# A change to a kernel

A Trainium2 kernel in raw Bass. Each change is traced through the code before it is run; then its result is given, and at the end why.

## The inputs

From the reference program:

~~~python
D_MODEL = 1024
BATCH = 1
SEQ = 256
DEPTH = 2
BRANCH_WIDTH = 512
N_BRANCHES = 3
SWA_Q_HEADS = 8
SWA_KV_HEADS = 2
SWA_GROUP = SWA_Q_HEADS // SWA_KV_HEADS
SWA_HEAD_DIM = BRANCH_WIDTH // SWA_Q_HEADS
WINDOW = 128
N_BUCKETS = 32
MAX_DISTANCE = 128
CONV_CHANNELS = BRANCH_WIDTH
CONV_WIDTH = 31
MLA_HEADS = 8
MLA_Q_RANK = 256
MLA_KV_RANK = 128
MLA_NOPE_DIM = 64
MLA_ROPE_DIM = 32
MLA_V_DIM = BRANCH_WIDTH // MLA_HEADS
ROPE_THETA = 10000.0
Q_BLOCK = 128
D_FF = 4 * D_MODEL
EPS = 1e-6
NEG_INF = -1e30
IN_SPLIT_SIZES = (
    SWA_Q_HEADS * SWA_HEAD_DIM,
    SWA_KV_HEADS * SWA_HEAD_DIM,
    SWA_KV_HEADS * SWA_HEAD_DIM,
    2 * CONV_CHANNELS,
    MLA_Q_RANK,
    MLA_KV_RANK,
    MLA_ROPE_DIM,
    N_BRANCHES * D_MODEL,
)
IN_COLS = sum(IN_SPLIT_SIZES)
IN_SPLIT_POINTS = tuple(sum(IN_SPLIT_SIZES[: i + 1]) for i in range(len(IN_SPLIT_SIZES) - 1))
GRID_W = 64
CTX_LEN = 256
RET_HEADS = 4
RET_DK = 128
RET_DV = 128
RET_CHUNK = 128
NA_HEADS = 8
def setup_inputs(seed=0):
    out = dict(first_inputs(seed))
    for name, value in second_inputs(seed + 1).items():
        if name != "x":
            out[name + "_2"] = value
    return out
def setup_inputs(seed=0):
    import zlib
    import numpy as np
    out = dict(_drawn_inputs(seed))
    spreads = {}
    factors = {'swa_sinks': 7.705,
     'g_q_norm': 8.0,
     'g_kv_norm': 4.817,
     'b_dw': 2.871,
     'b_conv_ln': 5.753,
     'ctx_2': 3.421,
     'b_mod_2': 5.042,
     'ab_log_decay_2': 28.64,
     'ab_rpb_2': 64.0,
     'pool_scale_2': 5.812,
     'moe_b_r1_2': 40.706,
     'moe_b_r2_2': 46.406}
    for name, (base, spread) in spreads.items():
        noise = np.random.default_rng([zlib.crc32(name.encode()), seed]).standard_normal(out[name].shape)
        drawn = base * np.exp(spread * noise) if base else spread * noise
        out[name] = jnp.asarray(drawn.astype(out[name].dtype))
    for name, factor in factors.items():
        out[name] = (out[name] * factor).astype(out[name].dtype)
    return out
~~~

## The kernel

This version passes the check below. Parts that the changes do not touch are left out, as marked.

~~~python
from contextlib import ExitStack
import numpy as np
import concourse.bass as bass
from concourse import mybir
F32 = mybir.dt.float32
F32R = mybir.dt.float32r
I32 = mybir.dt.int32
ALU = mybir.AluOpType
ACT = mybir.ActivationFunctionType
AX = mybir.AxisListType
P = 128
T = 256
D = 1024
KT = D // P
# ... lines 15 to 26 left out
EXPERTS, GROUPS, PER_GROUP = 32, 4, 8
RET = 4
GRID = 64
# ... lines 30 to 33 left out
MOD_CHUNKS = 12
# ... lines 35 to 61 left out
GROUP_OF = 4
TURNS = EXPERTS // GROUP_OF
SLOTS = 64
MAX_ROUNDS = T // SLOTS
# ... lines 66 to 74 left out
    at, out = 0, {}
# ... lines 76 to 79 left out
PARAM, N_PARAM = columns([
    ("g_final", KT), ("g_mix", 2 * KT), ("g_mlp", 2 * KT), ("g_q", 2 * 2), ("g_kv", 2),
    ("w_dw", 2 * CT * TAPS), ("b_dw", 2 * CT), ("g_conv", 2 * CT), ("b_conv", 2 * CT),
    ("cond", KT * 2), ("b_mod", 2 * 48), ("ln_g", 4 * KT), ("ln_b", 4 * KT), ("pool_scale", KT),
    ("sinks", 2 * HEADS), ("rel_bias", N_BUCKETS * HEADS), ("log_decay", 2 * RET),
    ("b_router", 2 * 36), ("w_router", 2 * KT * 36)])
CONST, N_CONST = columns([
    ("ident", P), ("ones", P), ("mask_cur", P), ("mask_prev", P), ("lower", P),
    ("swap64", P), ("before", P), ("slot_no", SLOTS), ("full", MAX_ROUNDS), ("na_mask", GRID), ("rope_freq", 1), ("rope_sign", 1), ("sum4", 2 * MOD_CHUNKS), ("left_f", 2), ("left_b", 2),
    ("rank4", 2 * GROUPS), ("rank8", 2 * PER_GROUP)])
CONST2, N_CONST2 = columns([
    ("dist_f", 384), ("dist_b", 384), ("diag", 384), ("dec_f", T), ("dec_b", T),
    ("axial_cos", T), ("axial_sin", T)])
def bucket_thresholds():
    n = np.arange(0, 4096)
    nf = np.maximum(n, 16).astype(np.float32)
    large = 16 + (np.log(nf / np.float32(16)) / np.float32(np.log(8.0)) * np.float32(16)).astype(np.int32)
    b = np.where(n < 16, n, np.minimum(large, 31))
    return [int(np.argmax(b >= k)) for k in range(1, N_BUCKETS)]
def shape_constants():
    p = np.arange(P)
    c = np.zeros((P, N_CONST), np.float32)
    def put(name, v):
        a, b = CONST[name]
        c[:, a:b] = v
    put("ident", np.eye(P))
    put("ones", 1.0)
    put("mask_cur", np.where(p[None, :] <= p[:, None], 0.0, NEG))
    put("mask_prev", np.where(p[None, :] > p[:, None], 0.0, NEG))
    put("lower", p[None, :] <= p[:, None])
    put("before", p[:, None] < p[None, :])
    put("slot_no", np.arange(SLOTS)[None, :])
    put("full", SLOTS * np.arange(MAX_ROUNDS)[None, :])
    put("swap64", (p[:, None] + 64) % P == p[None, :])
    qc, kc = (p % GRID)[:, None], np.arange(GRID)[None, :]
    w0 = np.clip(qc - 8, 0, GRID - 16)
    put("na_mask", np.where((kc >= w0) & (kc < w0 + 16), 0.0, NEG))
    freq = np.exp(np.float32(-np.log(10000.0)) * np.arange(16, dtype=np.float32) / np.float32(16))
    put("rope_freq", freq[p % 16][:, None])
    put("rope_sign", np.where(p % 32 < 16, -1.0, 1.0)[:, None])
    token = p[:, None] + P * np.arange(2)[None, :]
    put("sum4", p[:, None] % 32 == np.arange(2 * MOD_CHUNKS)[None, :])
    put("left_f", T - 1 - token)
    put("left_b", token)
    put("rank4", np.tile(np.arange(GROUPS, 0, -1), 2)[None, :])
    put("rank8", np.tile(np.arange(PER_GROUP, 0, -1), 2)[None, :])
# ... lines 126 to 142 left out
    band = np.zeros((P, 4, 2, T), np.float32)
# ... lines 144 to 150 left out
class Signals:
    def __init__(self, nc, stack, counted):
        self.nc, self.stack, self.counted = nc, stack, counted
        self.sems, self.count, self.at = {}, {}, {}
        self.engine, self.owner = None, {}
    def sem(self, kind):
        if kind not in self.sems:
            self.sems[kind] = self.stack.enter_context(self.nc.semaphore(kind))
        return self.sems[kind]
    def give(self, ins, kind, *key):
        assert self.owner.setdefault(kind, self.engine) == self.engine, f"{kind}: one engine raises a semaphore"
        self.count[kind] = self.count.get(kind, 0) + 1
        if key:
            self.at[(kind, *key)] = (kind, self.count[kind])
        ins.then_inc(self.sem(kind), 1)
        return self.count[kind]
    def note(self, event, kind, value):
        self.at[event] = (kind, value)
    def of(self, *event):
        if self.counted:
            return self.counted[event]
        return self.at.get(event, ("not_counted_yet", 1))
    def wait(self, eng, *event):
        kind, value = self.of(*event)
        eng.wait_ge(self.sem(kind), value)
    def value(self, *event):
        kind, value = self.of(*event)
        assert kind == event[0] or not self.counted, f"{event}: raised as {kind}"
        return value
    def base(self, kind, value=None):
# ... lines 181 to 183 left out
def two_blocks_kernel(nc, stream, experts, tokens, ctx_tokens, params, consts, consts2, pool_band, positions,
                      na_bias, out, counted):
    stack = ExitStack()
    with stack:
        def sb(name, shape, dt=F32):
            return stack.enter_context(nc.sbuf_tensor(name, shape, dt))
        S = Signals(nc, stack, counted)
# ... lines 191 to 202 left out
        stat = sb("stat", [P, 2, 512])
        small = sb("small", [P, 384])
        par = sb("par", [P, N_PARAM])
        con = sb("con", [P, N_CONST])
        pos_i = sb("pos_i", [P, T + 2], I32)
        norm_cols = sb("norm_cols", [P, 3, 4 * KT])
        banks = [stack.enter_context(nc.psum_tensor(f"bank{i}", [P, 512], F32)) for i in range(4)]
        sums = [stack.enter_context(nc.psum_tensor(f"sums{i}", [P, 512], F32)) for i in range(4)]
        def prm(name, i=0, n=1):
            a = PARAM[name][0] + i
            return par[:, a:a + n]
        def cst(name, i=0, n=None):
            a, b = CONST[name]
            return con[:, a + i:(b if n is None else a + i + n)]
        ident, ones = cst("ident"), cst("ones")
# ... lines 218 to 236 left out
        PL = carve(arena, [("band", 8, T), ("rows", 4, 2 * T)])
# ... lines 238 to 249 left out
        M, MS = carve(wide, m_spec), carve(split["wide"], m_spec)
        m2_spec = [("place", 2, GROUP_OF * SLOTS), ("weighted", 2, GROUP_OF * 2 * SLOTS), ("y_low", 512)]
        M2, M2S = (carve(v.rearrange("p a b -> p (a b)"), m2_spec) for v in (scratch, split["scratch"]))
        rows_low = split["smax"][:, 2:6, :]
# ... lines 254 to 258 left out
        weight_of = smax[:, 0, 0:64].rearrange("p (t e) -> p t e", t=2)
        member = smax[:, 0, 64:128].rearrange("p (t e) -> p t e", t=2)
        rank = smax[:, 0, 128:192].rearrange("p (t e) -> p t e", t=2)
        rounds_i = sb("rounds", [P, 2], I32)
# ... lines 263 to 265 left out
        def rounds_of(eng, i):
            S.wait(eng, "rounds", i)
            return eng.value_load(rounds_i[0:1, 0:1], min_val=1, max_val=MAX_ROUNDS)
# ... lines 269 to 293 left out
        def open_bank(pe, *fill):
            b = fills["n"] % 4
            last = fills["free"][b]
            if last is not None:
                S.wait(pe, "read", *last)
            S.note(("bank", *fill), "bank", b)
            fills["free"][b] = fill
            fills["n"] += 1
            return banks[b]
        def open_side(pe, *fill):
            b = side_fills["n"] % 4
            last = side_fills["free"][b]
            if last is not None:
                S.wait(pe, "read", *last)
# ... lines 308 to 310 left out
            return sums[b]
        def filled(ins, *fill):
            S.give(ins, "filled", *fill)
        def take(eng, *fill):
            S.wait(eng, "filled", *fill)
            return bank_of(*fill)
        def read(kind, value, *fill):
            S.note(("read", *fill), kind, value)
        @block.sync
        def _(sp):
            S.engine = "sync"
            def load_chunk(n, frees=None):
# ... lines 323 to 329 stand in the diff
                    for q in range(EXPERT_CHUNKS * GROUP_OF):
                        e, t = q // EXPERT_CHUNKS, q % EXPERT_CHUNKS
                        if t == 1 and not (first and e < 2):
                            continue
                        if first and i and q == EXPERT_RING - 1:
                            S.wait(sp, "chunk_used", C_POOL)
                        if not first or e >= 2:
                            sp.wait_ge(S.sem(f"moe{i}_{FREED_BY[t]}"), it * 4 + (e - 1))
                        n = i * EXPERTS * EXPERT_CHUNKS + q
                        src = experts[bass.ds(turn_no * 12 + n, 1), :, :].rearrange("a p c -> p (a c)")
                        sp.dma_start(expert_slots[q % EXPERT_RING], src)\
                          .then_inc(S.sem(f"moe{i}_landed{q % EXPERT_RING}"), 16)
                if i == 0:
                    S.wait(sp, "chunk_used", C_POOL - 1)
# ... lines 344 to 346 left out
                S.wait(sp, "rounds", i)
# ... lines 348 to 352 left out
            sp.dma_start(con[:, :], consts).then_inc(S.sem("consts_landed"), 16)
            sp.dma_start(x[:, :, :], tokens).then_inc(S.sem("tokens_landed"), 16)
            sp.dma_start(par[:, :], params).then_inc(S.sem("params_landed"), 16)
            n = 0
            while n < N_CHUNKS:
# ... lines 358 to 360 left out
                if mlp:
                    kind, done = S.of("mlp_done_base", mlp[0])
                    with sp.Fori(0, MLP_CHUNKS // 4 - 1) as i:
                        for j in range(4):
                            sp.wait_ge(S.sem("mlp_chunk_done"), i * 4 + (done + j + 1))
# ... lines 366 to 373 left out
            for b in range(4):
                h_pair_ready(sp, 1, 1, b)
                sp.dma_start(out[:, 2 * b:2 * b + 2, :], x[:, 2 * b:2 * b + 2, :]).then_inc(S.sem("stored"), 16)
            sp.wait_ge(S.sem("stored"), 4 * 16)
        @block.gpsimd
        def _(pool):
# ... lines 380 to 389 left out
            pool.dma_start(PL["band"], pool_band.rearrange("p (a b) -> p a b", a=8)).then_inc(S.sem("band_landed"), 16)
        @block.tensor
        def _(pe):
# ... lines 393 to 398 left out
            def product(dst, terms, first=True):
                for i, (a, b) in enumerate(terms):
                    mm = pe.matmul(dst, a, b, start=(first and i == 0), stop=(i == len(terms) - 1))
                return mm
# ... lines 403 to 416 left out
            def transposed(dst, src):
                return pe.transpose(dst, src, ident)
# ... lines 419 to 496 left out
            def open_attended(l, pair):
                b = 1 + 2 * (pair % 2)
                if pair >= 2:
                    S.wait(pe, "read", "y", l, pair - 2)
# ... lines 501 to 527 left out
            def to_model(src, chunk_at, wait_for, *fill):
                for i in range(4):
# ... lines 530 to 535 left out
                    bank = open_bank(pe, *fill, i)
                    for j in range(2):
                        c = (column_pair_from + j) * P
                        mm = product(bank[:, j * T:(j + 1) * T], [(w[:, k, c:c + P], src(k)) for k in range(KT)])
                    filled(mm, *fill, i)
                    used_with(n, *S.at[("filled", *fill, i)])
            def zero_sums(*read_by):
                if read_by:
# ... lines 544 to 550 stand in the diff
                for b in range(4):
                    if fills["free"][b] is not None:
                        S.wait(pe, "read", *fills["free"][b])
            def mlp(l):
                n0 = chunk_mlp(l)
                banks_free()
                fb, rb, db = S.base("filled"), S.of("mlp_hidden_base", l)[1], S.base("mlp_chunk_done")
                S.note(("mlp_filled_base", l), "filled", fb)
                S.note(("mlp_done_base", l), "mlp_chunk_done", db)
                lb = S.of("mlp_low_base", l)[1]
                def three(dst, w_hi, w_lo, v_hi, v_lo, start, stop):
                    pe.matmul(dst, w_hi, v_hi, start=start, stop=False, skip_group_check=True)
# ... lines 563 to 575 left out
                    mm.then_inc(S.sem("filled"), 1)
# ... lines 577 to 793 left out
            def na_weigh(u):
# ... lines 795 to 798 left out
                if u == 0:
                    for b in range(2):
                        S.wait(pe, "read", *side_fills["free"][b])
# ... lines 802 to 811 left out
            def out_half(c, half, buf):
                n = C_ABOUT + c
                hi, lo = ab_weights(n, half, buf)
                for i in range(2):
                    if c == 0:
                        bank = sums[2 + i]
                        if half == 0:
                            S.wait(pe, "read", *side_fills["free"][2 + i])
# ... lines 820 to 845 left out
            def layer_norm_sums(i, s):
                bank = open_bank(pe, "sum", "post", i, s)
                for b in range(4):
                    pe.wait_ge(S.sem("added"), S.value("added", i, s, b))
# ... lines 850 to 852 left out
                bank = open_bank(pe, "sum2", "post", i, s)
                for b in range(4):
                    pe.wait_ge(S.sem("post_squares"), S.value("post_squares", i, s, b))
                    for k in (2 * b, 2 * b + 1):
# ... lines 857 to 885 stand in the diff
                    ins.then_inc(S.sem(f"moe{i}_{kind}"), 1)
                def landed(it, q):
                    raised(f"landed{q % EXPERT_RING}", it, 16 * (q // EXPERT_RING + 1), 32)
                    return expert_slots[q % EXPERT_RING]
                def gather(buf, j, bank):
                    for a in range(2):
                        k = 2 * j + a
                        c = (k % 4) * P
                        mm = product(bank[:, a * T:(a + 1) * T],
                                     [(MS["by_token"][:, t, k * P:(k + 1) * P], place_split[buf][:, t, :]) for t in range(2)]
                                     + [(rows_low[:, 2 * t + k // 4, c:c + P], place_split[buf][:, t, :]) for t in range(2)])
                    give(mm, "gather_done")
# ... lines 898 to 909 left out
                def turn(it, e, buf):
                    raised("hidden", it, e + 1, 4)
                    for j in range(2):
                        transposed(banks[1][:, j * P:(j + 1) * P], M["hidden"][:, j * P:(j + 1) * P])
                    for t in range(2):
                        mm = transposed(banks[1][:, T + t * P:T + (t + 1) * P],
                                        weighted_at[buf][:, t, 2 * e * SLOTS:2 * (e + 1) * SLOTS])
                    give(mm, "turn_done")
                def down(it, e):
                    raised("turned", it, e + 1, 4)
                    w = landed(it, 3 * e + 2).rearrange("p (k c) -> p k c", k=4)
                    for k in range(4):
                        at = (k % 2) * P + (k // 2) * 64
                        for half in range(2):
# ... lines 924 to 936 stand in the diff
                        if not last:
                            if e == 0:
                                raised("placed", it, 2, 1)
                            raised("gather_kept", it, 4 + e, 4)
                            gather(1 - buf, e, banks[3])
                        turn(it, e, buf)
                        raised("y_kept", it, e + 1, 4)
                        spread((e + 1) % 2)
                        down(it, e)
                rounds = rounds_of(pe, i)
# ... lines 947 to 963 stand in the diff
            moe(0)
            layer_norm_sums(0, 1)
            w = chunk(C_POOL)[:, 0:2048].rearrange("p (g k c) -> p g k c", g=4, k=2)
            def pool_rows(g):
                h_pair_ready(pe, 0, 1, g)
                bank = open_bank(pe, "pool_rows", g)
                for t in range(2):
                    mm = product(bank[:, t * T:(t + 1) * T],
                                 [(h[:, 2 * g + k, t * P:(t + 1) * P], w[:, g, k, :]) for k in range(2)])
                filled(mm, "pool_rows", g)
            def pool_band_of(g):
# ... lines 975 to 982 stand in the diff
            pool_rows(1)
            pool_band_of(0)
            pool_rows(2)
            pool_band_of(1)
# ... lines 987 to 991 left out
            moe(1)
            layer_norm_sums(1, 1)
        @block.scalar
        def _(act):
# ... lines 996 to 1016 left out
            def copy_mod(l):
                S.wait(act, "mod_product", l, MOD_CHUNKS - 1)
# ... lines 1019 to 1032 left out
            def turned(l, u, n):
# ... lines 1034 to 1048 left out
            def block_1(l):
# ... lines 1050 to 1109 left out
                def high(i, j, part):
                    slot = (n0 + j) % RING
                    act.wait_ge(S.sem(f"slot_landed{slot}"), i * 16 + 16 * ((n0 + j) // RING + 1))
                    if j or not isinstance(i, int) or i:
                        act.wait_ge(S.sem("filled" if part == 0 else "mlp_chunk_done"),
                                    i * 4 + ((fb if part == 0 else db) + j - 1))
                    act.activation(HI[("up", "down")[part]][:, j % 2, :], ring[:, slot, 2048 * part:2048 * part + 2048],
                                   ACT.Copy).then_inc(S.sem("mlp_high"), 1)
                def step(i, last=False):
                    for j in range(4):
# ... lines 1120 to 1122 left out
                        act.wait_ge(S.sem("filled"), i * 4 + (fb + j + 1))
                        act.wait_ge(S.sem("mlp_hidden"), i * 4 + (hb + j - 1))
                        act.activation(hid[:, j % 2, :], banks[j][:, :], ACT.Relu).then_inc(S.sem("relued"), 1)
# ... lines 1126 to 1224 left out
            for u in range(16 + 3):
# ... lines 1226 to 1231 left out
                if 2 <= u < 18:
                    turned("na", u - 2, 512)
                if u == 4:
                    ab_high(C_ABOUT + 1, 0, 0, (C_ABOUT, 0))
                if u >= 3 and (u - 3) % 4 == 3:
                    pair = (u - 3) // 4
                    S.wait(act, "filled", "y", "na", pair)
                    S.give(act.activation(Y_HIGH[:, 4 + pair, :], sums[pair % 2][:, T * (pair // 2):T * (pair // 2) + T], ACT.Copy),
# ... lines 1240 to 1254 stand in the diff
                    src = experts[bass.ds(turn_no * 12 + n, 1), :, :].rearrange("a p c -> p (a c)")
                    act.dma_start(expert_slots[q % EXPERT_RING], src)\
                       .then_inc(S.sem(f"moe{i}_landed{q % EXPERT_RING}"), 16)
                def turn(it, g, last=False):
                    for e in range(GROUP_OF):
                        act.wait_ge(S.sem(f"moe{i}_up_done"), it * 4 + (e + 1))
                        act.activation(M["silu"], banks[0][:, 0:T], ACT.Silu).then_inc(S.sem(f"moe{i}_silued"), 1)
                        if e < 2:
                            load_up(g, e + 2)
                        elif not last:
                            load_up(g + 1, e - 2)
                        act.wait_ge(S.sem(f"moe{i}_turn_done"), it * 4 + (e + 1))
                        act.activation(M["turned"][:, e % 2, 0:T], banks[1][:, 0:T], ACT.Copy)\
                           .then_inc(S.sem(f"moe{i}_turned"), 1)
                        act.activation(smax[:, 1, T:2 * T], banks[1][:, T:2 * T], ACT.Copy,
                                       accum_out=slot_weight[:, e % 2:e % 2 + 1]).then_inc(S.sem(f"moe{i}_weight_summed"), 1)
                        act.wait_ge(S.sem(f"moe{i}_down_done"), it * 4 + (e + 1))
                        act.wait_ge(S.sem(f"moe{i}_weight_summed"), it * 4 + (e + 1))
                        act.activation(MS["y"], banks[2][:, :], ACT.Copy, scale=slot_weight[:, e % 2:e % 2 + 1])\
                           .then_inc(S.sem(f"moe{i}_y_high"), 1)
                S.wait(act, "rounds", i)
# ... lines 1276 to 1286 left out
            def post_norm(i, s):
# ... lines 1288 to 1291 left out
                last = (i, s) == (1, 1)
                for b in range(3):
                    act.wait_ge(S.sem("scaled_by_root"), S.value("scaled_by_root", i, s, b))
                    for k in (2 * b, 2 * b + 1):
                        if last:
                            ins = act.activation(x[:, k, :], x[:, k, :], ACT.Identity, scale=prm("ln_g", 3 * KT + k),
                                                 bias=prm("ln_b", 3 * KT + k))
                        else:
# ... lines 1300 to 1313 stand in the diff
            post_norm(1, 0)
            moe(1)
            post_norm(1, 1)
        @block.vector
        def _(dve):
            S.engine = "vector"
            def link(ins):
                n = S.give(ins, "dve_step")
                dve.wait_ge(S.sem("dve_step"), n)
            def done(ins, *fill):
                read("dve_read", S.give(ins, "dve_read"), *fill)
# ... lines 1325 to 1353 left out
            def first_steps():
# ... lines 1355 to 1363 left out
                c1 = 6.28125
# ... lines 1365 to 1522 left out
            def block_1(l):
# ... lines 1524 to 1607 left out
                def low(i, j, part):
                    slot = (n0 + j) % RING
                    dve.wait_ge(S.sem("mlp_high"), i * 8 + (wb + 2 * j + part + 1))
# ... lines 1611 to 1857 left out
            def scale_x():
                v = flat(x[:, :, :])
                link(dve.tensor_scalar(v, v, float(ALPHA), None, ALU.mult))
            def residual(i, s, j, bank_for, kind, gate=None):
                for b in range(4):
                    bank, fill = bank_for(b)
                    for q in range(2):
                        k = 2 * b + q
                        g = gate(k) if gate else modv(i, j, k)
                        ins = dve.scalar_tensor_tensor(out=x[:, k, :], in0=bank[:, q * T:(q + 1) * T], scalar=g,
                                                       in1=x[:, k, :], op0=ALU.mult, op1=ALU.add)
                    n = S.give(ins, "added", i, s, b)
                    if fill:
                        read("added", n, *fill)
                dve.wait_ge(S.sem("added"), S.count["added"])
# ... lines 1873 to 1882 left out
            def one_hot(dst, vals, top, rank, tmp, tmp1, n):
                link(dve.tensor_reduce(top, vals, AX.X, ALU.max))
                link(dve.tensor_tensor(tmp, vals, top.unsqueeze(2).to_broadcast([P, 2, n]), ALU.is_ge))
                link(dve.tensor_tensor(tmp, tmp, rank, ALU.mult))
                link(dve.tensor_reduce(tmp1, tmp, AX.X, ALU.max))
                link(dve.tensor_tensor(dst, tmp, tmp1.unsqueeze(2).to_broadcast([P, 2, n]), ALU.is_equal))
            def route(i):
                r = smax[:, 1, 0:256]
                def piece(a, *dims):
                    v = r[:, a:a + int(np.prod(dims))]
                    return v.rearrange("p (a b) -> p a b", a=dims[0]) if len(dims) == 2 else v
                lg, tmp4, oh4 = piece(0, 2, 36), piece(72, 2, 4), piece(80, 2, 4)
                m4, c4, gate = piece(88, 2), piece(90, 2), piece(92, 2)
# ... lines 1896 to 1901 stand in the diff
                m = S.give(ins, "dve_read")
                read("dve_read", m, "router", i)
                dve.wait_ge(S.sem("dve_read"), m)
                g = lg[:, :, 0:4]
                one_hot(oh4, g, m4, cst("rank4").rearrange("p (a b) -> p a b", a=2), tmp4, c4, GROUPS)
                S.give(dve.tensor_tensor(small[:, 0:8].rearrange("p (a b) -> p a b", a=2), g,
                                         m4.unsqueeze(2).to_broadcast([P, 2, 4]), ALU.subtract), "router_shifted", i)
                for t in range(2):
                    ins = dve.tensor_tensor(prod[:, t], lg[:, t, 4:36].rearrange("p (g e) -> p g e", g=4),
                                            oh4[:, t].unsqueeze(2).to_broadcast([P, 4, 8]), ALU.mult)
# ... lines 1912 to 1918 left out
                link(dve.tensor_tensor(tmp8, oh1, oh2, ALU.add))
                by_group = "p (g e) -> p g e"
                for t in range(2):
                    ins = dve.tensor_tensor(member[:, t, :].rearrange(by_group, g=4),
                                            tmp8[:, t].unsqueeze(1).to_broadcast([P, 4, 8]),
                                            oh4[:, t].unsqueeze(2).to_broadcast([P, 4, 8]), ALU.mult)
                give_link(ins, "members", i)
                def keep_low(t, half):
                    dve.wait_ge(S.sem("rows_high"), S.value("rows_high", i, t, half))
                    bank = bank_of("rows", i, t, half)
# ... lines 1929 to 1952 stand in the diff
                fullest, more = small[:, 10:11], small[:, 12:14]
                n = S.give(dve.tensor_reduce(fullest, bank[:, 64:96], AX.X, ALU.max), "dve_read")
                read("dve_read", n, "rank", i)
                dve.wait_ge(S.sem("dve_read"), n)
                link(dve.tensor_scalar(flat2(rank), flat2(rank), -1.0, None, ALU.add))
                link(dve.tensor_scalar(small[:, 16:16 + MAX_ROUNDS], cst("full"), fullest, None, ALU.is_lt))
                link(dve.tensor_reduce(more[:, 0:1], small[:, 16:16 + MAX_ROUNDS], AX.X, ALU.add))
# ... lines 1960 to 1967 stand in the diff
                        ranks = rank[:, t, bass.ds(g * 4, 4)].unsqueeze(2).to_broadcast(four)
# ... lines 1969 to 1974 stand in the diff
                        w = weight_of[:, t, bass.ds(g * 4, 4)].unsqueeze(2).unsqueeze(3).to_broadcast(twice)
                        at = place_split[buf][:, t, :].bitcast(F32).rearrange("p (e s) -> p e s", e=GROUP_OF).unsqueeze(2)
                        ins = dve.tensor_tensor(weighted_at[buf][:, t, :].rearrange("p (e a s) -> p e a s", e=GROUP_OF, a=2),
                                                at.to_broadcast(twice), w, ALU.mult)
                def keep_gathered(it, j, buf, bank):
                    dve.wait_ge(S.sem(f"moe{i}_gather_done"), it * 4 + (j + 1))
                    dve.tensor_copy(flat2(gathered[buf][:, 2 * j:2 * j + 2, :]), bank[:, :])\
                       .then_inc(S.sem(f"moe{i}_gather_kept"), 1)
# ... lines 1983 to 1988 stand in the diff
                           .then_inc(S.sem(f"moe{i}_hidden"), 1)
                        if not last:
                            keep_gathered(it + 1, e, 1 - buf, banks[3])
                        dve.wait_ge(S.sem(f"moe{i}_weight_summed"), it * 4 + (e + 1))
                        dve.tensor_scalar(MS["turned"][:, e % 2, T:2 * T], banks[1][:, T:2 * T], 0.0, None, ALU.is_gt)\
                           .then_inc(S.sem(f"moe{i}_slots_turned"), 1)
                        dve.wait_ge(S.sem(f"moe{i}_y_high"), it * 4 + (e + 1))
# ... lines 1996 to 2008 stand in the diff
                    experts_of(rnd * TURNS + (TURNS - 2), TURNS - 2, 0)
                    experts_of(rnd * TURNS + (TURNS - 1), TURNS - 1, 1, last=True)
# ... lines 2011 to 2019 stand in the diff
                bank = take(dve, "pool_rows", g)
                read("pool_rows_kept", S.give(dve.tensor_copy(PL["rows"][:, g, :], bank[:, :]), "pool_rows_kept", g), "pool_rows", g)
            for k in range(KT):
                ins = dve.tensor_tensor(small[:, 8 + k:9 + k], prm("pool_scale", k), modv(1, 2, k), ALU.mult)
            link(ins)
            dve.wait_ge(S.sem("x_scaled"), S.value("x_scaled", 0, 1))
            def pool_bank(b):
                fill = ("pool", b)
                return take(dve, *fill), fill
            residual(1, 0, 2, pool_bank, None, gate=lambda k: small[:, 8 + k:9 + k])
# ... lines 2030 to 2037 left out
def pack_weights(a):
    out = np.zeros((N_CHUNKS, P, CW), np.float32)
    def put(n, v, at=0):
        v = v.reshape(P, -1)
        out[n, :, at:at + v.shape[1]] = v
    r = np.arange
    for l in range(LAYERS):
        w = by_partition(a["w_in"][l])
        pe = 2176 + r(32)
        tiles = []
# ... lines 2048 to 2072 left out
        for half in range(2):
# ... lines 2074 to 2084 left out
    for name, at in first_col.items():
        put(AB_CHUNK[name], w[:, :, at:at + 512])
    w = by_partition(a["ab_w_out_2"][0])
    for half in range(2):
# ... lines 2089 to 2100 left out
def pack_params(a):
    out = np.zeros((P, N_PARAM), np.float32)
    def put(name, v):
        i, j = PARAM[name]
        out[:, i:j] = v
# ... lines 2106 to 2123 left out
        half, qc = p // GRID, p % GRID
# ... lines 2125 to 2127 left out
def layout(inputs):
# ... lines 2129 to 2131 left out
    c, c2, band = shape_constants()
# ... lines 2133 to 2145 left out
    ins = {}
    for name, (shape, dtype) in shapes.items():
        ins[name] = nc.dram_tensor(f"in_{name}", shape, mybir.dt.from_np(dtype), kind="ExternalInput").ap()
# ... lines 2149 to 2158 left out
        ins, out = program(nc, shapes)
# ... lines 2160 to 2163 left out
~~~

## The check

Each version is built for the chip and then run in the instruction-level simulator with its race detector on. The run must end, and the outputs must be finite and agree with the reference within bounds. A version can fail by a data race, a semaphore race, a deadlock, NaN or inf, wrong values, a read of memory that it has not written, or a refusal by the build. The simulator fills memory that was never written with NaN and refuses most reads of bytes that still belong to an earlier tile.

## Change 1, to the kernel above

~~~diff
--- before.py
+++ after.py
@@ -323,7 +323,7 @@
                 if n >= RING:
                     S.wait(sp, "chunk_used", slot_before(n))
                 if n == C_POOL:
-                    S.wait(sp, "moe_summed", 0)
+                    S.wait(sp, "moe_summed", 0, 1)
                 sp.dma_start(ring[:, slot_of(n), :], stream[n]).then_inc(S.sem(f"slot_landed{slot_of(n)}"), 16)
             def load_experts(i):
                 def turn(it, turn_no, first=False):
@@ -544,7 +544,7 @@
                     S.wait(pe, *read_by)
                 zero = S_zero
                 for b in range(4):
-                    mm = pe.matmul(sums[b][:, :], zero, con[:, 0:512], start=True, stop=False, skip_group_check=True)
+                    mm = pe.matmul(sums[b][:, 0:2], zero, con[:, 0:2], start=True, stop=False, skip_group_check=True)
                 return mm
             S_zero = small[:, 256:384]
             def banks_free():
@@ -857,29 +857,40 @@
                         mm = pe.matmul(bank[:, 0:T], ones, scratch[:, k, :], start=(k == 0), stop=(k == KT - 1))
                 filled(mm, "sum2", "post", i, s)
             def moe(i):
-                bank = open_bank(pe, "router", i)
                 for b in range(4):
                     h_pair_ready(pe, i, 0, b)
                     for k in (2 * b, 2 * b + 1):
-                        for t in range(2):
-                            mm = pe.matmul(bank[:, t * 64:t * 64 + 36], h[:, k, t * P:(t + 1) * P],
-                                           prm("w_router", (i * KT + k) * 36, 36), start=(k == 0 and t == 0),
-                                           stop=(k == KT - 1), skip_group_check=True)
+                        a = 64 * (k % 2)
+                        mm = pe.matmul(sums[k % 2][a:a + 36, 0:T], prm("w_router", (i * KT + k) * 36, 36), h[:, k, :],
+                                       start=(k < 2), stop=(k >= KT - 2))
+                        if k >= KT - 2:
+                            filled(mm, "router_rows", i, k % 2)
+                def rows(t, half):
+                    bank = open_bank(pe, "rows", i, t, half)
+                    for k in range(4):
+                        mm = transposed(bank[:, k * P:(k + 1) * P], h[:, 4 * half + k, t * P:(t + 1) * P])
+                    filled(mm, "rows", i, t, half)
+                rows(0, 0)
+                for part in range(2):
+                    pe.wait_ge(S.sem(f"router_kept{part}"), S.value(f"router_kept{part}", i))
+                S.note(("bank", "router", i), "bank", 7)
+                bank = sums[3]
+                for t in range(2):
+                    mm = product(bank[:, t * 64:t * 64 + 36],
+                                 [(stat[64 * part:64 * part + 36, part, T + t * P:T + (t + 1) * P],
+                                   ident[64 * part:64 * part + 36, 64 * part:64 * part + 36]) for part in range(2)])
                 filled(mm, "router", i)
-                for t in range(2):
-                    for half in range(2):
-                        bank = open_bank(pe, "rows", i, t, half)
-                        for k in range(4):
-                            mm = transposed(bank[:, k * P:(k + 1) * P], h[:, 4 * half + k, t * P:(t + 1) * P])
-                        filled(mm, "rows", i, t, half)
-                zero_sums("added", 0, i, 3)
+                rows(1, 0)
+                rows(0, 1)
+                rows(1, 1)
                 S.wait(pe, "members", i)
-                bank = open_bank(pe, "rank", i)
+                S.note(("bank", "rank", i), "bank", 6)
+                bank = sums[2]
                 product(bank[:, 0:32], [(cst("before"), member[:, 0, :])])
                 product(bank[:, 32:64], [(ones, member[:, 0, :]), (cst("before"), member[:, 1, :])])
                 filled(product(bank[:, 64:96], [(ones, member[:, 0, :]), (ones, member[:, 1, :])]), "rank", i)
-                pe.wait_ge(S.sem("rows_low"), S.value("rows_low", i, 1, 1))
-                banks_free()
+                zero_sums("read", "rank", i)
+                first_banks = [S.of("bank", "rows", i, t, half)[1] for half in range(2) for t in range(2)]
                 def raised(kind, it, add, per_turn):
                     pe.wait_ge(S.sem(f"moe{i}_{kind}"), it * per_turn + add)
                 def give(ins, kind):
@@ -924,13 +935,16 @@
                             mm = pe.matmul(banks[2][64 * half:64 * half + 64, :], M["turned"][:, e % 2, at:at + 64],
                                            w[:, k, 512 * half:512 * half + 512], start=(k == 0), stop=(k == 3))
                     give(mm, "down_done")
-                def spread(before):
+                def spread(before, last=False):
                     for m in range(4):
                         for part in (MS["y"], M2S["y_low"]):
                             for n in (m, m + 4):
                                 a, c = 64 * (n // 4), m * P
-                                pe.matmul(sums[n // 2][:, (n % 2) * T:(n % 2 + 1) * T], part[a:a + 64, c:c + P],
-                                          MS["turned"][a:a + 64, before, T:2 * T], start=False, stop=False, skip_group_check=True)
+                                mm = pe.matmul(sums[n // 2][:, (n % 2) * T:(n % 2 + 1) * T], part[a:a + 64, c:c + P],
+                                               MS["turned"][a:a + 64, before, T:2 * T], start=False,
+                                               stop=(last and part is M2S["y_low"]), skip_group_check=True)
+                        if last and m % 2 == 1:
+                            S.give(mm, "moe_summed", i, m // 2)
                 def experts_of(it, buf, last=False):
                     for e in range(GROUP_OF):
                         gate_up(it, e, buf)
@@ -947,17 +961,16 @@
                 with pe.Fori(0, rounds) as rnd:
                     raised("placed", rnd, 1, TURNS)
                     for j in range(4):
-                        gather(0, j, banks[3 - j])
+                        if j % 2 == 0:
+                            pe.wait_ge(S.sem("rows_low"), S.value("rows_low", i, 1, j // 2))
+                        gather(0, j, banks[first_banks[j]])
                     with pe.Fori(0, TURNS // 2 - 1) as g:
                         for b in range(2):
                             experts_of(rnd * TURNS + g * 2 + b, b)
                     experts_of(rnd * TURNS + (TURNS - 2), 0)
                     experts_of(rnd * TURNS + (TURNS - 1), 1, last=True)
                 pe.wait_ge(S.sem(f"moe{i}_y_kept"), rounds * EXPERTS + 1)
-                spread(1)
-                for b in range(4):
-                    mm = pe.matmul(sums[b][:, :], S_zero, con[:, 0:512], start=False, stop=True, skip_group_check=True)
-                S.give(mm, "moe_summed", i)
+                spread(1, last=True)
                 fills["n"] = 0
                 fills["free"] = [None] * 4
             layer_norm_sums(0, 0)
@@ -975,8 +988,9 @@
                 pe.wait_ge(S.sem("pool_rows_kept"), S.value("pool_rows_kept", g))
                 bank = open_bank(pe, "pool", g)
                 for j in range(2):
-                    mm = product(bank[:, j * T:(j + 1) * T],
-                                 [(PL["rows"][:, g, t * T + j * P:t * T + (j + 1) * P], PL["band"][:, 2 * g + t, :]) for t in range(2)])
+                    for t, (c0, c1) in enumerate(((0, P + 8), (P - 8, T))):
+                        mm = pe.matmul(bank[:, j * T + c0:j * T + c1], PL["rows"][:, g, t * T + j * P:t * T + (j + 1) * P],
+                                       PL["band"][:, 2 * g + t, c0:c1], start=(j == 0 and t == 0), stop=True, skip_group_check=True)
                 filled(mm, "pool", g)
             pe.wait_ge(S.sem("band_landed"), 16)
             pool_rows(0)
@@ -1240,15 +1254,23 @@
                            "y_high", pair)
             ab_high(C_ABOUT + 1, 1, 0, (C_ABOUT + 1, 0))
             def moe(i):
-                for t in range(2):
-                    for half in range(2):
-                        bank = take(act, "rows", i, t, half)
-                        S.give(act.activation(MS["by_token"][:, t, 512 * half:512 * half + 512], bank[:, :], ACT.Copy),
-                               "rows_high", i, t, half)
+                def rows_high(t, half):
+                    bank = take(act, "rows", i, t, half)
+                    S.give(act.activation(MS["by_token"][:, t, 512 * half:512 * half + 512], bank[:, :], ACT.Copy),
+                           "rows_high", i, t, half)
+                S.wait(act, "filled", "router_rows", i, 1)
+                S.give(act.activation(stat[64:100, 1, T:2 * T], sums[1][64:100, 0:T], ACT.Copy), "router_kept1", i)
+                scale_x(i, 0, range(0, 2))
+                rows_high(0, 0)
+                scale_x(i, 0, range(2, 4))
+                rows_high(1, 0)
+                rows_high(0, 1)
+                rows_high(1, 1)
                 S.wait(act, "router_shifted", i)
                 S.give(act.activation(small[:, 0:8], small[:, 0:8], ACT.Exp), "router_exps", i)
                 S.wait(act, "top_shifted", i)
                 S.give(act.activation(small[:, 8:10], small[:, 8:10], ACT.Exp), "top_exps", i)
+                scale_x(i, 0, range(4, KT))
                 def load_up(turn_no, e):
                     q = EXPERT_CHUNKS * e + 1
                     n = i * EXPERTS * EXPERT_CHUNKS + q
@@ -1300,14 +1322,16 @@
                             ins = act.activation(h[:, k, :], x[:, k, :], ACT.Identity, scale=norm_col(i, s, "h_gain", k),
                                                  bias=norm_col(i, s, "h_shift", k))
                     S.give(ins, "h_act", i, s, b)
-                if last:
-                    return
-                for k in range(KT):
+                if s and not last:
+                    scale_x(i, s, range(KT))
+            def scale_x(i, s, tiles):
+                for k in tiles:
                     if k == 6:
                         act.wait_ge(S.sem("h_dve"), S.value("h_dve", i, s))
                     ins = act.activation(x[:, k, :], x[:, k, :], ACT.Identity, scale=norm_col(i, s, "x_gain", k),
                                          bias=norm_col(i, s, "x_shift", k))
-                S.give(ins, "x_scaled", i, s)
+                    if k == KT - 1:
+                        S.give(ins, "x_scaled", i, s)
             post_norm(0, 0)
             moe(0)
             post_norm(0, 1)
@@ -1896,6 +1920,11 @@
                 le, tmp8, oh1, oh2 = piece(96, 2, 8), piece(112, 2, 8), piece(128, 2, 8), piece(144, 2, 8)
                 m1, m2, c1, w1, w2 = piece(160, 2), piece(162, 2), piece(164, 2), piece(166, 2), piece(168, 2)
                 prod = r[:, 192:256].rearrange("p (t g e) -> p t g e", t=2, g=4)
+                S.wait(dve, "filled", "router_rows", i, 0)
+                S.give(dve.tensor_copy(stat[0:36, 0, T:2 * T], sums[0][0:36, 0:T]), "router_kept0", i)
+                dve.tensor_scalar(MS["turned"][:, 1, T:2 * T], con[:, 0:T], 0.0, None, ALU.mult)
+                dve.tensor_scalar(M2S["y_low"], con[:, 0:512], 0.0, None, ALU.mult)
+                dve.tensor_scalar(MS["y"], con[:, 0:512], 0.0, None, ALU.mult).then_inc(S.sem(f"moe{i}_y_kept"), 1)
                 bank = take(dve, "router", i)
                 for t in range(2):
                     ins = dve.tensor_tensor(lg[:, t, :], bank[:, t * 64:t * 64 + 36], prm("b_router", 36 * i, 36), ALU.add)
@@ -1929,24 +1958,24 @@
                     low = dve.tensor_tensor(rows_low[:, 2 * t + half, :], bank[:, :],
                                             MS["by_token"][:, t, 512 * half:512 * half + 512].bitcast(F32), ALU.subtract)
                     read("rows_low", S.give(low, "rows_low", i, t, half), "rows", i, t, half)
+                def weights():
+                    S.wait(dve, "router_exps", i)
+                    link(dve.tensor_reduce(gate, small[:, 0:8].rearrange("p (a b) -> p a b", a=2), AX.X, ALU.add))
+                    S.wait(dve, "top_exps", i)
+                    link(dve.tensor_scalar(w1, small[:, 8:10], 1.0, None, ALU.add))
+                    link(dve.tensor_tensor(w1, w1, gate, ALU.mult))
+                    link(dve.reciprocal(w1, w1))
+                    link(dve.tensor_tensor(w2, w1, small[:, 8:10], ALU.mult))
+                    link(dve.tensor_tensor(oh1, oh1, w1.unsqueeze(2).to_broadcast([P, 2, 8]), ALU.mult))
+                    link(dve.tensor_tensor(oh2, oh2, w2.unsqueeze(2).to_broadcast([P, 2, 8]), ALU.mult))
+                    link(dve.tensor_tensor(oh1, oh1, oh2, ALU.add))
+                    for t in range(2):
+                        ins = dve.tensor_tensor(weight_of[:, t, :].rearrange(by_group, g=4),
+                                                oh1[:, t].unsqueeze(1).to_broadcast([P, 4, 8]),
+                                                oh4[:, t].unsqueeze(2).to_broadcast([P, 4, 8]), ALU.mult)
+                    link(ins)
                 keep_low(0, 0)
-                S.wait(dve, "router_exps", i)
-                link(dve.tensor_reduce(gate, small[:, 0:8].rearrange("p (a b) -> p a b", a=2), AX.X, ALU.add))
-                S.wait(dve, "top_exps", i)
-                link(dve.tensor_scalar(w1, small[:, 8:10], 1.0, None, ALU.add))
-                link(dve.tensor_tensor(w1, w1, gate, ALU.mult))
-                link(dve.reciprocal(w1, w1))
-                link(dve.tensor_tensor(w2, w1, small[:, 8:10], ALU.mult))
-                link(dve.tensor_tensor(oh1, oh1, w1.unsqueeze(2).to_broadcast([P, 2, 8]), ALU.mult))
-                link(dve.tensor_tensor(oh2, oh2, w2.unsqueeze(2).to_broadcast([P, 2, 8]), ALU.mult))
-                link(dve.tensor_tensor(oh1, oh1, oh2, ALU.add))
-                for t in range(2):
-                    ins = dve.tensor_tensor(weight_of[:, t, :].rearrange(by_group, g=4),
-                                            oh1[:, t].unsqueeze(1).to_broadcast([P, 4, 8]),
-                                            oh4[:, t].unsqueeze(2).to_broadcast([P, 4, 8]), ALU.mult)
-                link(ins)
-                for t, half in ((0, 1), (1, 0), (1, 1)):
-                    keep_low(t, half)
+                keep_low(1, 0)
                 bank = take(dve, "rank", i)
                 dve.scalar_tensor_tensor(out=flat2(rank), in0=bank[:, 0:64], scalar=1.0, in1=flat2(member),
                                          op0=ALU.add, op1=ALU.mult)
@@ -1960,8 +1989,9 @@
                 link(dve.tensor_scalar(more[:, 0:1], more[:, 0:1], 1.0, None, ALU.max))
                 link(dve.tensor_scalar(more[:, 1:2], more[:, 0:1], -1.0, None, ALU.add))
                 give_link(dve.tensor_copy(rounds_i[:, :], more), "rounds", i)
+                return keep_low, weights
             def moe(i):
-                route(i)
+                keep_low, weights = route(i)
                 def place(it, g, buf):
                     four = [P, GROUP_OF, SLOTS]
                     for t in range(2):
@@ -1969,6 +1999,7 @@
                         ins = dve.tensor_tensor(place_split[buf][:, t, :].rearrange("p (e s) -> p e s", e=GROUP_OF),
                                                 cst("slot_no").unsqueeze(1).to_broadcast(four), ranks, ALU.is_equal)
                     ins.then_inc(S.sem(f"moe{i}_placed"), 1)
+                def weigh_places(it, g, buf):
                     dve.wait_ge(S.sem(f"moe{i}_placed"), it + 1)
                     twice = [P, GROUP_OF, 2, SLOTS]
                     for t in range(2):
@@ -1983,6 +2014,7 @@
                 def experts_of(it, g, buf, last=False):
                     if not last:
                         place(it + 1, g + 1, 1 - buf)
+                        weigh_places(it + 1, g + 1, 1 - buf)
                     for e in range(GROUP_OF):
                         dve.wait_ge(S.sem(f"moe{i}_silued"), it * 4 + (e + 1))
                         dve.tensor_tensor(M["hidden"], banks[0][:, T:2 * T], M["silu"], ALU.mult)\
@@ -1996,13 +2028,16 @@
                         dve.scalar_tensor_tensor(out=M2S["y_low"], in0=banks[2][:, :], scalar=slot_weight[:, e % 2:e % 2 + 1],
                                                  in1=MS["y"].bitcast(F32), op0=ALU.mult, op1=ALU.subtract)\
                            .then_inc(S.sem(f"moe{i}_y_kept"), 1)
-                dve.tensor_scalar(MS["turned"][:, 1, T:2 * T], con[:, 0:T], 0.0, None, ALU.mult)
-                dve.tensor_scalar(M2S["y_low"], con[:, 0:512], 0.0, None, ALU.mult)
-                dve.tensor_scalar(MS["y"], con[:, 0:512], 0.0, None, ALU.mult).then_inc(S.sem(f"moe{i}_y_kept"), 1)
-                with dve.Fori(0, rounds_of(dve, i)) as rnd:
-                    place(rnd * TURNS, 0, 0)
+                rounds = rounds_of(dve, i)
+                first_banks = [S.of("bank", "rows", i, t, half)[1] for half in range(2) for t in range(2)]
+                place(0, 0, 0)
+                keep_low(0, 1)
+                keep_low(1, 1)
+                weights()
+                with dve.Fori(0, rounds) as rnd:
                     for j in range(4):
-                        keep_gathered(rnd * TURNS, j, 0, banks[3 - j])
+                        keep_gathered(rnd * TURNS, j, 0, banks[first_banks[j]])
+                    weigh_places(rnd * TURNS, 0, 0)
                     with dve.Fori(0, TURNS // 2 - 1) as g:
                         for b in range(2):
                             experts_of(rnd * TURNS + g * 2 + b, g * 2 + b, b)
@@ -2011,9 +2046,12 @@
                     dve.tensor_scalar(flat2(rank), flat2(rank), -float(SLOTS), None, ALU.add)\
                        .then_inc(S.sem(f"moe{i}_ranks_left"), 1)
                     dve.wait_ge(S.sem(f"moe{i}_ranks_left"), rnd + 1)
-                S.wait(dve, "moe_summed", i)
+                    place(rnd * TURNS + TURNS, 0, 0)
                 dve.wait_ge(S.sem("x_scaled"), S.value("x_scaled", i, 0))
-                residual(i, 1, 5, lambda b: (sums[b], None), None)
+                def moe_bank(b):
+                    S.wait(dve, "moe_summed", i, b % 2)
+                    return sums[b], None
+                residual(i, 1, 5, moe_bank, None)
                 post_norm(i, 1)
             moe(0)
             for g in range(4):
~~~

### Trace

1. The diff, hunk by hunk.
   - sync: the pool chunk waits on `("moe_summed", 0, 1)`.
   - `zero_sums`: the matmul shrinks to columns 0:2 of each `sums` bank.
   - PE `moe`: the router runs transposed into `sums[0][0:36]` and `sums[1][64:100]`, is copied to `stat`, and is turned back into `sums[3]`. Rank moves to `sums[2]`. Row transposes are reordered.
   - `spread`: gains `last`, with `moe_summed` raised twice.
   - PE rounds: `first_banks`, and `rows_low` waits inside.
   - pool band: column ranges 0:136 and 120:256.
   - ACT: rows reordered, `scale_x` split up.
   - DVE: zero writes move early, `weights` moves late, `place` splits from `weigh_places`, and the residual waits per bank.

2. Do two-column zero matmuls leave the sums wrong? `start=True` clears the written bits of the whole 2 KiB bank in every quadrant written (Trainium skill, PSUM page). Output covers 128 partitions, so all four quadrants clear. The first `spread(1)` reads the zeroed `y`, `y_low` and `turned` and writes both 256-column halves of all four banks: columns 0:2 add to zero, the rest overwrite. Every later add meets a set bit. The removed closing matmul added zero only. The MLP's use is partly left out; its sums get the same cleared bits.

3. Are `sums[0]`, `sums[1]` free for the router? `layer_norm_sums` on the PE waits for `added` at all four b, and `moe` follows it. Residual reads are therefore finished. Tiles k=0,2,4,6 go to part 0 and 1,3,5,7 to part 1. `start=(k < 2)` starts each chain once; k=6 and k=7 signal `router_rows` 0 and 1. Output is [36,256] at partitions 0 or 64, with a 36-column stationary.

4. Who writes `stat` before the PE reads it? DVE fills `stat[0:36,0,256:512]` and raises `router_kept0`; ACT fills `stat[64:100,1,256:512]` and raises `router_kept1`. The PE waits for both. Products use K=36 at start 0 or 64 with matching identity blocks, output [128,36] at columns 0 and 64. The second `start` clears bits under a finished result, not data. Could normalisation still read `stat`? Every `h` pair is ready before these fills, hence the scaling that used it is done.

5. Does `bank_of` accept 6 and 7? Its body is left out, as is the end of `open_side`; ACT and DVE do take side fills by name, but the numbering is unseen. Nothing printed contradicts 4+b.

6. Rank and clearing: members implies the router read of `sums[3]`, since DVE waits on `dve_read` first. `zero_sums("read", "rank", i)` waits for the DVE read of `sums[2]`. `sums[0]` and `sums[1]` were read before their kept signals. No bank is cleared under a reader.

7. Can the three queues lock? PE: router rows, rows(0,0), kept waits, router, rows(1,0), (0,1), (1,1), members, rank. ACT: kept1, two x tiles, rows_high(0,0), two tiles, (1,0), (0,1), (1,1), then exponentials. DVE: kept0, router work, members, keep_low(0,0), keep_low(1,0), rank, rounds, place, keep_low(0,1), (1,1), weights. rows_high never needs a DVE step later than kept0. Exponentials need only shifts that DVE issues before the first keep_low. No cycle.

8. First gathers: four consecutive `open_bank` calls give a permutation of 0..3, and `first_banks` lists (0,0), (1,0), (0,1), (1,1), the issue order. rows_low values are 1, 2, 3, 4. j=0 waits for 2 and uses banks of fills one and two for j=0,1; their data k=0..3 is half 0 for both t. j=2 waits for 4, covering half 1. Each bank's rows are read before the overwrite.

9. Later rounds: is a bank still read when a gather lands in it? With TURNS=8, the PE waits `placed >= 8*rnd+1`. DVE issues that place after the last `y_low`, which itself waited for the ACT readers of banks 0, 1 and 2. DVE is strict FIFO, and a `ranks_left` wait stands in between. Bank 3 was kept in turn 6.

10. `placed` counts: initial place makes 1; each round adds 7 inside and 1 at the end. Round 0 ends at 9, which is round 1's start requirement; `weigh_places` waits for 8*rnd+1. The middle turn it=3 waits for 5 before weighing turn 4. The final surplus place reads finished ranks and writes `place_split[0]`, last read by the gather for turn 6, whose `gather_done` DVE awaited. Later users of wide follow DVE's `added`.

11. Does `turn` read unwritten `weighted_at[0]`? Weighing now follows keep_gathered but precedes the first `hidden`, for which the PE waits. Turn 0 is covered. Weights finish with `link(ins)` before the loop.

12. Do delayed weights lose inputs? Rank work writes `small` 10, 12:14 and 16:20; weights read 0:10. `oh1`, `oh2`, `oh4` sit in `smax[:,1,0:256]`; ACT's expert output uses columns 256 up. They stay intact.

13. Early zero writes: `y_low` lies in scratch, read last by the `sum2` matmuls, which the PE finished before router_rows. `wide` already takes `by_token` writes in this window; rows of `h` are separate live data. `y_kept` begins at 1 as the end test `rounds*32+1` expects.

14. `moe_summed`: after m=1, n=0,1,4,5 complete `sums[0]`, `sums[2]`; after m=3, `sums[1]`, `sums[3]`. Residual uses b%2, which matches exactly. PE writes of 1 and 3 beside reads of 0 and 2 hit other banks. Sync waits on the second signal.

15. `scale_x`: ACT overwrites x after its own `h` reads; k=6 waits for `h_dve`. Keys (0,0), (1,0) finish in `moe`, (0,1) in `post_norm`, each with one `x_scaled`; DVE residual waits.

16. Pool: j=0,t=0 clears the bank and writes 0:136; t=1 adds on 120:136 and overwrites 136:256. j=1 finds cleared bits at 256 up and repeats that. Values hold if the band reaches at most eight tokens across the boundary; its building lines are left out.

17. Forecast: no fault is found. The riskiest new access is the gather into the row banks, closed by `pe.wait_ge(S.sem("rows_low"), S.value("rows_low", i, 1, j // 2))`. Remaining doubt is the unseen band width, aliases and bank numbering. A pass is expected.

Verdict before the run: it passes the check (chance of passing: 80 in 100).

### Result

The version failed with a data race.

~~~text
PsumBankConflict: PSUM bank conflict (core 0): PE WRITE(sums3) and the earlier PE WRITE(sums3) both use PSUM bank 7, partitions 0-31, and nothing orders them: the earlier instruction is PE instruction #5951 and engine PE is only synchronized with PE instructions through #5946. PSUM collision: two Tensor Engine matmuls from different row tiles (stationary operands at SBUF partitions 0 and 64, tiling mode 64x128) write the same PSUM bank quadrant (partitions 0-127 and 0-127) without ordering. The PE array runs different row tiles of one tiling mode concurrently; on trn2 this is NRT error 1004 (PSUM_COLLISION) at 4 or more fp32 columns per matmul and silently wrong sums at 1-2 columns.
Prior Instruction I-5076 :  PE Matmult wait:S[router_kept1]>=1 out=[dt.float32@sums3_set:[[512, 128], [1, 36]]] in=[dt.float32@con_set:[[1082, 36], [1, 36]], dt.float32@stat_set+256:[[1024, 36], [1, 128]]] start_tensor_calc=True stop_tensor_calc=False tile_size=(64, 128) tile_position=(0, 0) 
Current Instruction I-5077 :  PE Matmult out=[dt.float32@sums3_set:[[512, 128], [1, 36]]] in=[dt.float32@con_set+69312:[[1082, 36], [1, 36]], dt.float32@stat_set+66304:[[1024, 36], [1, 128]]] start_tensor_calc=False stop_tensor_calc=True tile_size=(64, 128) tile_position=(64, 0) 
~~~

## Trying a fix

The message names two PE writes of `sums3`, bank 7. The prior instruction, I-5076, is the first term of `product`: `tile_position=(0, 0)`, `start_tensor_calc=True`, after the wait on `router_kept1`. The current one, I-5077, is the second term: 36 rows of `stat` and of the identity from partition 64, `tile_position=(64, 0)`, with no wait. Both write all 128 partitions and the same 36 columns, so two row tiles of mode 64x128 meet in one bank. The change's list `for part in range(2)` brings this about. Its alternation also places part 1 of `t` 0 before part 0 of `t` 1. A repair must put a completion wait between the row tiles. Running both `t` for part 0 first needs one wait and leaves the sum in PSUM, but only the very first matmul may then clear the bank's bits. `spread` keeps row tile 0 in `sums[0:2]` and row tile 64 in `sums[2:4]`, so it lacks this slip.

~~~diff
--- before.py
+++ after.py
@@ -876,8 +876,14 @@
                 S.note(("bank", "router", i), "bank", 7)
                 bank = sums[3]
-                for t in range(2):
-                    mm = product(bank[:, t * 64:t * 64 + 36],
-                                 [(stat[64 * part:64 * part + 36, part, T + t * P:T + (t + 1) * P],
-                                   ident[64 * part:64 * part + 36, 64 * part:64 * part + 36]) for part in range(2)])
+                for part in range(2):
+                    if part == 1:
+                        S.wait(pe, "router_part", i)
+                    for t in range(2):
+                        mm = pe.matmul(bank[:, t * 64:t * 64 + 36],
+                                       stat[64 * part:64 * part + 36, part, T + t * P:T + (t + 1) * P],
+                                       ident[64 * part:64 * part + 36, 64 * part:64 * part + 36],
+                                       start=(part == 0 and t == 0), stop=(part == 1), skip_group_check=True)
+                    if part == 0:
+                        S.give(mm, "router_part", i)
                 filled(mm, "router", i)
                 rows(1, 0)
~~~

The wait covers both part 0 matmuls, which share a row tile, before either part 1 matmul starts. The first `start` clears the bank; `t` 1 overwrites on clear bits, and part 1 adds where part 0 set them. The wait is on earlier PE work, so it closes no cycle. It costs one more semaphore, whose total is not printed. A second fault may stand behind this early stop, likeliest in the aliases or the pool band, but the printed waits hold. Chance of passing: 80 in 100.

The patched version passed the check.

The run confirms that a wait between the row tiles clears the message and that no further fault shows in the simulator; the patched version was not run on a chip. The patch cures the fault and keeps the change. It gives up the overlap of the two row tiles, which one bank forbids. "A repair must put a completion wait between the row tiles" is too strong: one row tile, or separate banks, would also do.

## Why change 1 failed

The rule is in the message and in the Trainium skill's PSUM page: matmuls from different row tiles of one tiling mode run concurrently and may not write one bank and quadrant unordered, and queue order does not protect them. The page measured error 1004 at four or more fp32 columns, so a chip would be harmed too. Before the change each router matmul contracted all 128 partitions of `h`, hence one row tile and no such pair.

The trace in hindsight. Step 4 went wrong. It says "Products use K=36 at start 0 or 64 with matching identity blocks" and then only checks that a `start` "clears bits under a finished result". That treats PE matmuls as running one after another. The result was not sure to be finished either: part 1 of `t` 0, on the other row tile, could still be writing when part 0 of `t` 1 cleared the bank's bits. It also looked at the two values of `t`, not at the two parts inside one `product`, which accumulate into the same bytes. The start partitions, the row count and the common `bank = sums[3]` are all printed, so the row tiles were visible before the run.

Step 17, "no fault is found", inherits the miss. Step 5's doubt is settled in part by the message, which gives `sums3` its PSUM bank; that `bank_of` takes 6 and 7 is borne out by the patched version, which keeps both notes and passed. The recounts in steps 8, 10 and 14 hold, step 8's `rows_low` values for `moe(0)`; in `moe(1)` the count goes on from there, to 5 to 8.

To carry over. When a change splits a contraction into operands starting at different SBUF partitions such as 0 and 64 with K of at most 64, check that the resulting row tiles of one tiling mode do not write the same PSUM bank and quadrant, or are ordered by a wait or an explicit drain, even within one accumulation chain on the TensorEngine.
